# A change to a kernel

A Trainium2 kernel in raw Bass for eight cores. Each change is traced through the code before it is run; then its result is given, and at the end why.

## The inputs

From the reference program:

~~~python
D_MODEL = 1024
BATCH = 1
SEQ = 1024
DEPTH = 2
CHUNK = 64
N_EVEN = (DEPTH + 1) // 2
N_ODD = DEPTH // 2
D_FF = 4 * D_MODEL
RMS_EPS = 1e-6
RET_WIDTH = D_MODEL // 2
RET_HEADS = 4
RET_HEAD_DIM = RET_WIDTH // RET_HEADS
RET_ROPE_BASE = 10000.0
GN_EPS = 1e-5
POOL_WIDTH = D_MODEL - RET_WIDTH
POOL_WINDOWS = (2, 4, 8, 16)
POOL_GROUPS = len(POOL_WINDOWS)
POOL_GROUP_DIM = POOL_WIDTH // POOL_GROUPS
AB_IN_WIDTH = 4 * RET_WIDTH + POOL_WIDTH
AB_OUT_WIDTH = RET_WIDTH + POOL_WIDTH
ATT_HEADS = 16
ATT_HEAD_DIM = D_MODEL // ATT_HEADS
LEFT_CHUNKS = 8
BAND = (LEFT_CHUNKS + 1) * CHUNK
REL_CLIP = 128
N_REL = 2 * REL_CLIP + 1
NEG_INF = -1e30
kernel_name = "hybrid_retention_pool_chunkattn_trunk"
_drawn_inputs = setup_inputs
def setup_inputs(seed: int = 0) -> dict:
    key = jax.random.key(seed)
    ks = jax.random.split(key, 16)
    f32 = jnp.float32
    def nrm(k, shape, scale):
        return jax.random.normal(k, shape, f32) * scale
    return {
        "x": nrm(ks[0], (BATCH, SEQ, D_MODEL), 1.0),
        "mix_norm": 1.0 + nrm(ks[1], (DEPTH, D_MODEL), 0.05),
        "ffn_norm": 1.0 + nrm(ks[2], (DEPTH, D_MODEL), 0.05),
        "w_ffn_in": nrm(ks[3], (DEPTH, D_MODEL, D_FF), D_MODEL ** -0.5),
        "w_ffn_out": nrm(ks[4], (DEPTH, D_FF, D_MODEL), D_FF ** -0.5),
        "ab_w_in": nrm(ks[5], (N_EVEN, D_MODEL, AB_IN_WIDTH), D_MODEL ** -0.5),
        "ab_gn_gain": 1.0 + nrm(ks[6], (N_EVEN, RET_WIDTH), 0.05),
        "ab_w_pool": nrm(ks[7], (N_EVEN, POOL_GROUPS, POOL_GROUP_DIM, POOL_GROUP_DIM), POOL_GROUP_DIM ** -0.5),
        "ab_pool_scale": 1.0 + nrm(ks[8], (N_EVEN, POOL_WIDTH), 0.1),
        "ab_w_out": nrm(ks[9], (N_EVEN, AB_OUT_WIDTH, D_MODEL), AB_OUT_WIDTH ** -0.5),
        "c_w_qkv": nrm(ks[10], (N_ODD, D_MODEL, 3 * D_MODEL), D_MODEL ** -0.5),
        "c_rel_bias": nrm(ks[11], (N_ODD, ATT_HEADS, N_REL), 0.5),
        "c_w_out": nrm(ks[12], (N_ODD, D_MODEL, D_MODEL), D_MODEL ** -0.5),
        "final_norm": 1.0 + nrm(ks[13], (D_MODEL,), 0.05),
    }
def setup_inputs(seed=0):
    import zlib
    import numpy as np
    out = dict(_drawn_inputs(seed))
    spreads = {}
    factors = {'ab_gn_gain': 2.897, 'c_rel_bias': 2.669}
    for name, (base, spread) in spreads.items():
        noise = np.random.default_rng([zlib.crc32(name.encode()), seed]).standard_normal(out[name].shape)
        drawn = base * np.exp(spread * noise) if base else spread * noise
        out[name] = __import__('jax').numpy.asarray(drawn.astype(out[name].dtype))
    for name, factor in factors.items():
        out[name] = (out[name] * factor).astype(out[name].dtype)
    return out
~~~

## The kernel

This version passes the check below. Parts that the changes do not touch are left out, as marked.

~~~python
from contextlib import ExitStack
import concourse.bass as bass
from concourse import mybir
CORES = 8
P = 128
D = 1024
S = 1024
KT = D // P
OWN = S // CORES
CHUNK = 64
BACK = 8 * CHUNK
WIN = BACK + OWN
PRE = S - WIN
WB, PB = WIN // P, PRE // P
HW = WIN // 2
BANK = 512
RET_HEADS = 4
POOL_WINDOWS = (16, 8, 4, 2)
GROUPS = len(POOL_WINDOWS)
HALO = max(POOL_WINDOWS)
EDGE = max(POOL_WINDOWS)
FB = 4
PAIRS = 8
DH = 64
TURNED = ((3, (0, 1)), (5, (2, 3)), (6, (4, 5)), (7, (6,)), (None, (7,)))
TURNED_IN = {g: i for i, (g, _) in enumerate(TURNED)}
OUT1 = [(j, half) for j in range(KT // 2 - 2) for half in (0, 1)] + [
    (j, half) for half in (0, 1) for j in (KT // 2 - 2, KT // 2 - 1)]
RMS_EPS = 1e-6
GN_EPS = 1e-5
MASKED = -1e30
RET_TURN = 5
WARM_UP = 9
KB = PB + WB - 1
U_V0 = 0
U_K0 = U_V0 + KT // 2
U_HEAD = U_K0 + RET_HEADS
U_OUT0 = U_HEAD + 3 * RET_HEADS
U_MLP0 = U_OUT0 + KT
U_K1 = U_MLP0 + 2 * KT * FB
U_VQ = U_K1 + 1
U_K1B = U_VQ + 2 * KT
U_OUT1 = U_K1B + PAIRS - 1
# ... lines 44 to 51 stand in the diff
LAST_PARTS = ((0,), (1, 2))
Y_CUT = 384
AHEAD = 5
IN1 = [(j, p) for js in ((0, 1), *((j,) for j in range(2, 2 * FB))) for ps in ((0, 1), (2, 3)) for j in js for p in ps]
IN1_END = [max(n for n, (i, _) in enumerate(IN1) if i == j) for j in range(2 * FB)]
HIDDEN_TURN, HIDDEN_HI = 4, 5
C_K0 = 0
C_HEAD = C_K0 + RET_HEADS
C_OUT0 = C_HEAD + 3 * RET_HEADS
C_MLP0 = C_OUT0 + KT
C_K1 = C_MLP0 + KT * FB
PAIRS_FB = KT // 2
PRODUCTS = 7 * PAIRS_FB
SUMS = ("M5", "M7", "M6", "M3")
MINUS = ("M6", "M7", "M4")
HALF_SLOTS = 2 * SLOTS
EARLY = HALF_SLOTS - 1
def product_order():
    order = []
    for j in range(PAIRS_FB - 1):
        order += [(j, "M1"), (j, "M5"), (j, "M2")] + [(j - 1, "M4")] * (j > 0) + [(j, "M6"), (j, "M3"), (j, "M7")]
    j = PAIRS_FB - 1
    return order + [(j, "M1"), (j, "M5"), (j - 1, "M4"), (j, "M6"), (j, "M2"), (j, "M7"), (j, "M3"), (j, "M4")]
ORDER = product_order()
AT = {jm: x for x, jm in enumerate(ORDER)}
T_ID = 0
T_GN = T_ID + P
T_PS = T_GN + RET_HEADS
T_CNT = T_PS + GROUPS
T_KD = T_CNT + GROUPS * WB * EDGE
T_ALL = T_KD + RET_HEADS * KB
F32 = mybir.dt.float32
F32R = mybir.dt.float32r
ALU = mybir.AluOpType
ACT = mybir.ActivationFunctionType
AX = mybir.AxisListType
class Chain:
    def __init__(self, eng, sem):
        self.eng, self.sem, self.k = eng, sem, 0
    def link(self, ins):
        ins.then_inc(self.sem, 1)
        self.k += 1
        self.eng.wait_ge(self.sem, self.k)
def is_up(u):
    return U_MLP0 <= u < U_K1 and (u - U_MLP0) // KT % 2 == 0
def whole(n):
    return sum(not is_up(u) for u in range(n))
def places(first, more, skip_up=False):
    free, made, taken, products = [(i, None, N_UNITS) for i in range(first)], first, [], []
    for u in range(N_UNITS):
        if skip_up and is_up(u):
            if (u - U_MLP0) % KT == 0:
                for x in range(0, PRODUCTS, 2):
                    place, before, times = free.pop(0)
                    products += [(2 * place + half, before) for half in (0, 1)]
                    free.append((place, ("product", len(products) - 1), times - 1))
            taken.append((None, None))
            continue
        new = more.get(u, [])
        free = [(made + i, None, times) for i, times in enumerate(new)] + free
        made += len(new)
        place, before, times = free.pop(0)
        taken.append((place, before))
# ... lines 115 to 121 stand in the diff
    return 1 if LAND[u][1] is None else landing(LAND[u][1]) + 1
def halves(x):
    return x.rearrange("p (c n) -> p c n", c=2)
def trunk(nc, weights, x_in, gains_in, small, rot, decay, w_pool, bias_in, gain_in, out):
    with ExitStack() as ctx:
        def sb(name, shape, dt=F32):
            return ctx.enter_context(nc.sbuf_tensor(name, shape, dt))
        def sem(name):
            return ctx.enter_context(nc.semaphore(name))
        def place():
            return (nc.sbuf_base + 31) // 32 * 32
        def alias(name, shape, dt, offset):
            return nc.alloc_sbuf_tensor_at(name, shape, dt, offset=offset)
        x_at = place()
        X = sb("X", [P, KT, WIN])
        g_at = place()
        G_hi = sb("G_hi", [P, KT, HALO + WIN], F32R)
        G_lo = sb("G_lo", [P, KT, HALO + WIN], F32R)
        a_at = place()
        A_hi = sb("A_hi", [P, KT, WIN], F32R)
        A_lo = sb("A_lo", [P, KT, WIN], F32R)
        raw = sb("raw", [P, RAW, D])
        W_hi = sb("W_hi", [P, SLOTS, D], F32R)
        W_lo = sb("W_lo", [P, SLOTS, D], F32R)
        R = sb("R", [P, S])
        T = sb("T", [P, T_ALL])
# ... lines 148 to 154 stand in the diff
        KD = sb("KD", [P, RET_HEADS * KB])
        v_sum = sb("v_sum", [P, (PB + WB) * RET_HEADS])
        row = sb("row", [P, 4 * 2 * PAIRS])
# ... lines 158 to 166 stand in the diff
            return M[:, at:at + n]
        ident = T[:, T_ID:T_ID + P]
        Gp_hi = alias("Gp_hi", [P, KT, PRE], F32R, a_at)
        Gp_lo = alias("Gp_lo", [P, KT, PRE], F32R, a_at + 4 * KT * PRE)
        Xf = X[:, :, :].rearrange("p k n -> p (k n)")
        V0 = [Xf[:, BANK * b:BANK * (b + 1)] for b in range(PB + WB)]
        def a_lo(name, k, n):
            return alias(name, [P, n], F32, a_at + 4 * WIN * (KT + k))
        k_tok = a_lo("k_tok", 3, KB * P)
        kp = alias("kp", [P, PRE], F32, a_at + 4 * (WIN * (KT + 3) + KB * P))[:, :]
        state = [a_lo(f"state{h}", k, WB * P) for h, k in enumerate((5, 2, 6, 7))]
        cos, sin = m(0, S), m(1024, S)
        kT = [m(2048 + WIN * h, WIN) for h in range(RET_HEADS)]
        TR = m(4608, S)
        qT, q_dec, gate, sg, O, sq, probs = (m(5632 + WIN * i, WIN) for i in range(7))
        XP = m(5632, KT * PRE).rearrange("p (k n) -> p k n", k=KT)
        dec = m(10112, RET_HEADS * 2 * P)
        HWIN = HALO + WIN
        tok, summed = m(11136, HWIN), [m(11792, HWIN), TR[:, 0:HWIN]]
        pooled_y = m(12448, WIN)
        SQ = [TR, m(11136, S)]
        T_hi = alias("T_hi", [P, 3, PAIRS_FB, HW], F32R, m_at)
        T_lo = alias("T_lo", [P, 3, PAIRS_FB, HW], F32R, m_at + 4 * 3 * PAIRS_FB * HW)
        c_at = 6 * PAIRS_FB * HW
        c1 = [m(c_at + WIN * i, WIN) for i in (0, 1)]
        c2 = [m(c_at + WIN * (2 + i), WIN) for i in (0, 1)]
        SQ1, SS2 = [m(12160 + WIN * i, WIN) for i in (0, 1)], m(0, WIN)
        scaled = [m(c_at + WIN * (4 + i), WIN) for i in (0, 1)]
        diff, diff_g, b22_g, *t_sum = (m(c_at + WIN * 4 + HW * i, HW) for i in range(6))
        V1 = alias("V1", [P, WB, D], F32, a_at)
        ks_at = a_at + 4 * WB * D
        K_s = [[alias(f"K_s{i}{a}", [P, WIN], F32R, ks_at + 4 * WIN * (2 * i + a)) for a in (0, 1)] for i in (0, 1)]
        K_lo = [alias(f"K_lo{i}", [P, WIN], F32R, ks_at + 4 * WIN * (4 + i)) for i in (0, 1)]
        XT = m(0, D)
        Q_s = [alias(f"Q_s{a}", [P, PAIRS, P], F32R, m_at + 4 * (1024 + D * a)) for a in (0, 1)]
        Q_tok = O_tok = m(3072, D)
        AT_hi = alias("AT_hi", [P, KT, P], F32R, m_at + 4 * 4096)
        AT_lo = alias("AT_lo", [P, KT, P], F32R, m_at + 4 * 5120)
        prob = [m(6144 + WIN * i, WIN) for i in (0, 1)] + [
            alias(f"prob{i}", [P, WIN], F32, ks_at + 4 * WIN * (4 + i))[:, :] for i in (2, 3)]
        PT = [m(7424 + WIN * a, WIN) for a in (0, 1)]
        gain_row = m(8704, D)
        K_in = m(9728, WIN)
        bias = [m(10368 + WIN * i, WIN) for i in range(4)] + [Xf[:, D * IN_X:D * IN_X + WIN]]
        NBIAS = len(bias)
        N_hi = alias("N_hi", [P, KT, P], F32R, m_at + 4 * 1024)
        N_lo = alias("N_lo", [P, KT, P], F32R, m_at + 4 * 2048)
        h_relu = [m(6144 + BANK * i, BANK) for i in (0, 1)]
        h_sq = [m(7168 + BANK * i, BANK) for i in (0, 1)]
        Y = m(10752, D)
        XG = m(11776, D)
        XS = [m(9728 + BANK * i, BANK) for i in (0, 1)]
        H_hi = alias("H_hi", [P, KT * FB, P], F32R, g_at)
        H_lo = alias("H_lo", [P, KT * FB, P], F32R, g_at + 4 * KT * FB * P)
        more = [[alias(f"more{i}{lo}", [P, D], F32R, a_at + 4 * D * at) for lo, at in enumerate(pair)]
                for i, pair in enumerate(((WB, WB + 1), (0, 1), (2, 3), (WB + 2, WB + 3), (4, WB + 4)))]
        in_g_hi = alias("in_g_hi", [P, IN_G_SLOTS, D], F32R, g_at)
        in_g_lo = alias("in_g_lo", [P, IN_G_SLOTS, D], F32R, g_at + 4 * IN_G_SLOTS * D)
        in_g = alias("in_g", [P, ONCE + IN_G, D], F32, g_at + 8 * IN_G_SLOTS * D)
        def landed_at(u):
            n = LAND[u][0]
# ... lines 228 to 233 stand in the diff
        def raw_quarter(u, second):
            return landed_at(u).rearrange("p (m two c) -> p two m c", two=2, c=P)[:, second]
        def product_w(x, lo):
            at = BANK * (HALF_SPLIT[x][0] % 2)
            return (W_hi, W_lo)[lo][:, HALF_SPLIT[x][0] // 2, at:at + BANK]
        def blocks4(x):
            return x.rearrange("p (m c) -> p m c", c=P)
        def product_raw(fb, j, name):
            u1, u2 = up_units(fb, j)
            if name == "M5":
                return blocks4(sum5[:, :])
            return raw_quarter(u2 if name in ("M7", "M4") else u1, name in ("M2", "M3", "M4"))
        def up_units(fb, j):
            u = U_MLP0 + 2 * KT * fb + 2 * j
            return u, u + 1
        def up_bank(j, of):
            return ((4, 5, 6), (7, 2, 3))[j % 2][of]
        def up_ps(j, of):
            return PS[:, up_bank(j, of), 0:HW]
        def w_part(u, lo):
            n = SPLIT[u][0]
            if n < SLOTS:
                return (W_hi, W_lo)[lo][:, n, :]
            n -= SLOTS
# ... lines 258 to 264 stand in the diff
        x_again = [sem(f"x_again{i}") for i in (0, 1)]
        const_landed, const_set, rot_landed = sem("const_landed"), sem("const_set"), sem("rot_landed")
        gains_landed, first_landed, first_lo = sem("gains_landed"), sem("first_landed"), sem("first_lo")
        gp_hi, gp_ready = sem("gp_hi"), sem("gp_ready")
        dec_landed, wp_landed = sem("dec_landed"), sem("wp_landed")
        g_hi, g_ready, sq_ready, ss_added = sem("g_hi"), sem("g_ready"), sem("sq_ready"), sem("ss_added")
        stat_done, ss_ready, sd_ready, inv_ready = sem("stat_done"), sem("ss_ready"), sem("sd_ready"), sem("inv_ready")
        spread_done, r_ready = sem("spread_done"), sem("r_ready")
        v_done, v_read = sem("v_done"), sem("v_read")
        k_rot, k_turned, k_decayed = sem("k_rot"), sem("k_turned"), sem("k_decayed")
        state_done, state_ready = sem("state_done"), sem("state_ready")
        q_rot, q_decayed, gate_sg = sem("q_rot"), sem("q_decayed"), sem("gate_sg")
        score_done, p_ready, pv_done = sem("score_done"), sem("p_ready"), sem("pv_done")
        o_squared, gn_sd = sem("o_squared"), sem("gn_sd")
        gn_inv, o_scaled, ret_turned, gn_done = sem("gn_inv"), sem("o_scaled"), sem("ret_turned"), sem("gn_done")
        head_hi, head_ready = sem("head_hi"), sem("head_ready")
        pooled, mix_done, pool_hi, pool_ready = sem("pooled"), sem("mix_done"), sem("pool_hi"), sem("pool_ready")
        a_hi, a_ready = sem("a_hi"), sem("a_ready")
        v1_done, v1_read, q1_read = sem("v1_done"), sem("v1_read"), sem("q1_read")
        q1_turned, qs_hi, qs_ready = sem("q1_turned"), sem("qs_hi"), sem("qs_ready")
        x_turned, xt_copied = sem("x_turned"), sem("xt_copied")
        k1_hi, k1_ready = sem("k1_hi"), sem("k1_ready")
        bias_landed = [sem(f"bias_landed{i}") for i in range(NBIAS)]
        s_done, negm_ready, exp_done, share_ready = sem("s_done"), sem("negm_ready"), sem("exp_done"), sem("share_ready")
        pt_done, pt_ready, o_done, o_ready = sem("pt_done"), sem("pt_ready"), sem("o_done"), sem("o_ready")
        ot_done, at_hi, at_ready = sem("ot_done"), sem("at_hi"), sem("at_ready")
        xt_added, xt_sq, xt_sd, xt_inv, xg_ready = (
            sem("xt_added"), sem("xt_sq"), sem("xt_sd"), sem("xt_inv"), sem("xg_ready"))
        up_hi, up_ready, up_done, up_sum = sem("up_hi"), sem("up_ready"), sem("up_done"), sem("up_sum")
        q_kept, r_kept, u_kept, q_read = sem("q_kept"), sem("r_kept"), sem("u_kept"), sem("q_read")
        c12_made, c22_made, c21_made, x_made = sem("c12_made"), sem("c22_made"), sem("c21_made"), sem("x_made")
        diff_made, first_hi, first_ready = sem("diff_made"), sem("first_hi"), sem("first_ready")
        diff_scaled, b22_scaled, b2_hi, b2_ready = sem("diff_scaled"), sem("b22_scaled"), sem("b2_hi"), sem("b2_ready")
        t_made, t_hi, t2_ready, t3_ready, t4_ready = (
            sem("t_made"), sem("t_hi"), sem("t2_ready"), sem("t3_ready"), sem("t4_ready"))
        n_turned, n_hi, n_ready = sem("n_turned"), sem("n_hi"), sem("n_ready")
        h_relued, h_squared, h_turned = sem("h_relued"), sem("h_squared"), sem("h_turned")
        h_hi, h_ready = sem("h_hi"), sem("h_ready")
        gain_landed, out_landed = sem("gain_landed"), sem("out_landed")
        y_ready = [sem("y_ready0"), sem("y_ready1")]
        dve_step, act_step = sem("dve_step"), sem("act_step")
        block = ctx.enter_context(nc.Block())
        def pair_of(c):
            return 2 * (c % 2)
        def window_of(c):
            return PS[:, pair_of(c):pair_of(c) + 2, 0:HW]
        def value_bank(half, b):
            return ((2, 3, 4, 0, 1), (5, 2, 3, 4, 0))[half][b]
        V1_UNITS = [(U_VQ + KT * half + 2 * j, half, j) for half in (0, 1) for j in range(KT // 2)]
        def o_ps(n):
            return PS[:, 5, HW:HW + DH] if n % 2 == 0 else PS[:, 7, P:P + DH] if n < 2 * PAIRS - 3 else PS[:, 3, 0:DH]
        def ot_ps(i):
            pairs = TURNED[i][1]
            return PS[:, 4 if i == len(TURNED) - 1 else 2, 0:P * len(pairs)], slice(pairs[0], pairs[-1] + 1)
        def turned_at(k):
            return PS[:, (2, 3, 6, 7)[k % 4], P * (k // 4):P * (k // 4 + 1)]
        PT_PS = PSf[:, 6 * BANK:6 * BANK + WIN]
        @block.sync
        def _(sp):
            def unit(u):
                place, before = LAND[u]
                if before is not None and is_up(before):
                    fb, n = divmod(before - U_MLP0, 2 * KT)
                    sp.wait_ge(up_ready, PRODUCTS * fb + AT[n // 2, ("M3", "M4")[n % 2]] + 1)
                elif before is not None:
                    sp.wait_ge(w_lo, whole(before + 1))
                elif u >= U_IN_G:
# ... lines 332 to 337 stand in the diff
                    sp.dma_start(raw[:, 0, 0:BANK], weights[0, :, 0:BANK]).then_inc(first_landed, 16)
                sp.dma_start(XP[:, k, :], x_in[k, :, 0:PRE]).then_inc(xp_landed[k], 16)
                sp.dma_start(X[:, k, :], x_in[k, :, PRE:S]).then_inc(x_landed[k], 16)
                if k == 0:
                    sp.dma_start(raw[:, 0, BANK:D], weights[0, :, BANK:D]).then_inc(raw_landed[0], 16)
                elif k % 2 == 0:
                    unit(k // 2)
            for u in range(KT // 2, N_UNITS):
                unit(u)
            for half, cols in enumerate((slice(0, Y_CUT), slice(Y_CUT, D))):
                sp.wait_ge(y_ready[half], 1)
                sp.dma_start(out[:, cols], Y[:, cols]).then_inc(out_landed, 16)
            sp.wait_ge(out_landed, 32)
        @block.gpsimd
        def _(pool):
# ... lines 353 to 359 stand in the diff
                pool.dma_start(X[:, k, :], x_in[k, :, PRE:S]).then_inc(x_again[k // 4], 16)
            pool.wait_ge(r_ready, 3)
            for n in range(2 * PAIRS):
                if n >= NBIAS:
                    pool.wait_ge(negm_ready, n - NBIAS + 1)
                elif n == NBIAS - 1:
                    pool.wait_ge(xt_copied, 2)
                pool.dma_start(bias[n % NBIAS], bias_in[n]).then_inc(bias_landed[n % NBIAS], 16)
                if n == NBIAS - 1:
                    pool.dma_start(gain_row, gain_in).then_inc(gain_landed, 16)
        @block.tensor
        def _(pe):
            def passes(u, hi, lo):
                return (w_part(u, 0), hi), (w_part(u, 0), lo), (w_part(u, 1), hi)
            def col_unit(u, c, hi, lo, first=HALO, width=HW, order=range(KT), ready=None, before={}, prior=False):
                pe.wait_ge(w_lo, whole(u + 1))
                if c < 2:
                    pe.wait_ge(v_read, 5 + c)
                else:
                    pe.wait_ge(unit_read, c - 1)
                for n, k in enumerate(order):
                    if n in before:
                        before[n]()
                    if ready is not None:
                        pe.wait_ge(*ready(k))
                    for i, (w, x) in enumerate(passes(u, hi, lo)):
                        for half in (0, 1):
                            last = pe.matmul(PS[:, pair_of(c) + half, 0:width], w[:, P * k:P * (k + 1)],
                                             x[:, k, first + width * half:first + width * (half + 1)],
                                             start=(n == 0 and i == 0), stop=(n == KT - 1 and i == 2))
                        if prior:
                            x = Gp_hi if x is hi else Gp_lo
                            last = pe.matmul(PS[:, 4 + c % 2, 0:PRE], w[:, P * k:P * (k + 1)], x[:, k, :],
                                             start=(n == 0 and i == 0), stop=(n == KT - 1 and i == 2))
                last.then_inc(unit_done, 1)
            def row_tile(to, u, kk, hi, lo, start, stop):
                cols = slice(BANK * kk, BANK * (kk + 1))
                for i, (x, w) in enumerate(((hi, 0), (lo, 0), (hi, 1))):
                    last = pe.matmul(to, x, w_part(u, w)[:, cols], start=start and i == 0, stop=stop and i == 2)
                return last
            def spread(at, cols):
                for b in range(cols.shape[1]):
                    last = pe.transpose(PSf[:, at + P * b:at + P * (b + 1)], cols[:, b:b + 1].to_broadcast([P, P]), ident)
                return last
            def norm_sums(v, blocks, bank=6):
                pe.wait_ge(ss_added, KT * (v + 1))
                for b in range(blocks):
                    at = bank * BANK + P * b
                    last = pe.transpose(PSf[:, at:at + P], (SS2 if v == 2 else R)[:, P * b:P * (b + 1)], ident)
                last.then_inc(stat_done, 1)
            def norm_spread(v, blocks, bank=6):
                pe.wait_ge(inv_ready, v + 1)
                spread(bank * BANK, R_tok[:, 0:blocks]).then_inc(spread_done, 1)
            def wide(to, w, x):
                for c in range(0, WIN, BANK):
                    n = min(BANK, WIN - c)
                    last = pe.matmul(PSf[:, to * BANK + c:to * BANK + c + n], w, x[:, c:c + n], start=True, stop=True)
                return last
            def turn_keys(h):
                pe.wait_ge(k_rot, h + 1)
                if h:
                    pe.wait_ge(state_ready, h)
                for b in range(KB):
                    of = kp[:, P * b:P * (b + 1)] if b < PB else kT[h][:, P * (b - PB):P * (b - PB + 1)]
                    last = pe.transpose(PSf[:, 6 * BANK + P * b:6 * BANK + P * (b + 1)], of, ident)
                last.then_inc(k_turned, 1)
            def states(h):
                pe.wait_ge(k_decayed, h + 1)
                for b in range(KB):
                    at = 6 * BANK + P * max(0, b - PB + 1)
                    last = pe.matmul(PSf[:, at:at + P], k_tok[:, P * b:P * (b + 1)], V0[b][:, P * h:P * (h + 1)],
                                     start=(b == 0 or b >= PB), stop=(b >= PB - 1))
                last.then_inc(state_done, 1)
            def retention(h):
                def block(x, b):
                    return x[:, P * b:P * (b + 1)]
                pe.wait_ge(q_rot, h + 1)
                if h:
                    pe.wait_ge(gn_done, h)
                for b in range(WB):
# ... lines 440 to 458 left out
            def pool_product(i):
                if i == 0:
                    pe.wait_ge(wp_landed, 16)
                pe.wait_ge(pooled, i + 1)
                wide(6, WP[:, P * i:P * (i + 1)], pooled_y).then_inc(mix_done, 1)
# ... lines 464 to 511 left out
            for n in range(KT):
                col_unit(U_OUT0 + n, C_OUT0 + n, A_hi, A_lo, first=0, order=(0, 1, 2, 4, 5, 6, 3, 7),
                         ready=mixed if n == 0 else None, before={4: lambda: pool_product(GROUPS - 1)} if n == 0 else {})
# ... lines 515 to 533 left out
            for fb in range(FB):
# ... lines 535 to 567 left out
                if fb == 0:
                    pe.wait_ge(r_ready, 2)
# ... lines 570 to 590 left out
            for u, half, j in V1_UNITS:
# ... lines 592 to 608 left out
                if j == 0 and half == 0:
                    pe.wait_ge(r_ready, 3)
# ... lines 611 to 619 left out
            def key_tiles(g, ks):
                u = U_K1B + g - 1
# ... lines 622 to 635 left out
            def out_tile(j, half, kk):
                u, k = U_OUT1 + OUT1.index((j, half)), 2 * j + kk
# ... lines 638 to 656 left out
            def scores1(g, a):
# ... lines 658 to 663 left out
                if g:
# ... lines 665 to 667 left out
                    elif g - 2 in TURNED_IN:
# ... lines 669 to 705 left out
            for g in range(PAIRS):
# ... lines 707 to 723 left out
                elif g < PAIRS - 1:
# ... lines 725 to 776 left out
        def _(act):
# ... lines 778 to 783 left out
            def split_product(x):
# ... lines 785 to 788 left out
                if name == "M1":
                    act.wait_ge(raw_landed[LAND[u1][0]], 16 * landing(u1))
                elif name == "M4":
                    act.wait_ge(raw_landed[LAND[u2][0]], 16 * landing(u2))
                elif name in SUMS:
# ... lines 794 to 796 left out
            def split(u):
                if u >= N_UNITS:
                    return
                act.wait_ge(raw_landed[LAND[u][0]], 16 * landing(u))
# ... lines 801 to 803 left out
                elif u >= U_MORE_SLOTS:
                    act.wait_ge(o_done, 2 * PAIRS)
                elif u >= U_KEYS_SLOT:
                    act.wait_ge(s_done, 2 * PAIRS)
                elif u >= U_IN_G_SLOTS:
                    act.wait_ge(unit_done, whole(U_OUT1))
# ... lines 810 to 814 left out
            def norm_root(v, blocks):
                act.wait_ge(ss_ready, v + 1)
                act.activation(sd_tok[:, 0:blocks], ss_tok[:, 0:blocks], ACT.Sqrt, bias=eps[:, 0:1],
                               scale=1.0 / D).then_inc(sd_ready, 1)
            def norm_factor(v, width, bank=6, func=ACT.Copy):
                act.wait_ge(spread_done, v + 1)
                act.activation(R[:, 0:width], PSf[:, bank * BANK:bank * BANK + width], func).then_inc(r_ready, 1)
# ... lines 822 to 841 left out
            def decay_keys(h):
                act.wait_ge(k_turned, h + 1)
                if h == 0:
                    act.wait_ge(r_ready, 1)
# ... lines 846 to 898 left out
            for k in range(KT):
                ahead(U_OUT0, k)
                if k == 0:
                    pool_split(GROUPS - 1)
# ... lines 903 to 931 left out
            for fb in range(FB):
                for i, (j, name) in enumerate(ORDER):
# ... lines 934 to 953 left out
                    elif i in (PRODUCTS - 4, PRODUCTS - 2):
# ... lines 955 to 994 left out
            act.wait_ge(r_ready, 3)
# ... lines 996 to 1023 left out
            split(U_K1B + 2)
# ... lines 1025 to 1027 left out
            split(U_K1B + 3)
            exp(0)
            exp(1)
            for g in range(PAIRS):
                if g + 2 < PAIRS:
                    keys_hi(g + 2)
                if g + 3 < PAIRS:
# ... lines 1035 to 1037 left out
                    split(U_K1B + g + 4)
# ... lines 1039 to 1041 left out
                else:
                    i = U_OUT1 + 2 + 3 * (g + 3 - PAIRS)
# ... lines 1044 to 1076 left out
            def hidden_hi(j):
                act.wait_ge(h_turned, j + 1)
                act.wait_ge(w_lo, whole(U_IN_G + IN_G + ONCE))
# ... lines 1080 to 1103 left out
            act.activation(fin[:, 4:5], fin[:, 3:4], ACT.Sqrt, bias=eps[:, 0:1], scale=1.0 / D).then_inc(xt_sd, 1)
# ... lines 1105 to 1108 left out
        def _(dve):
            link = Chain(dve, dve_step).link
            def split(u):
                if u >= N_UNITS:
# ... lines 1113 to 1132 left out
            def inverse_root(v, blocks):
# ... lines 1134 to 1136 left out
                dve.wait_ge(r_ready, v + 1)
# ... lines 1138 to 1148 left out
            for k in range(KT):
# ... lines 1150 to 1154 left out
                if k == 0:
                    split_first(1, raw_landed[0], w_lo)
# ... lines 1157 to 1308 left out
            def split_product(x):
# ... lines 1310 to 1316 left out
                if name == "M1":
                    for u in up_units(fb, j):
                        dve.wait_ge(raw_landed[LAND[u][0]], 16 * landing(u))
# ... lines 1320 to 1331 left out
                elif name == "M2":
# ... lines 1333 to 1370 left out
            for k in range(KT):
                ahead(U_OUT0, k)
                if k == 0:
                    pool_low(GROUPS - 1)
# ... lines 1375 to 1387 left out
            for fb in range(FB):
                for i, (j, name) in enumerate(ORDER):
# ... lines 1390 to 1411 left out
                    elif i in (PRODUCTS - 4, PRODUCTS - 2):
# ... lines 1413 to 1421 left out
                for k in range(KT):
                    ahead(u, k)
                    if fb == 0 and k == 0:
                        dve.wait_ge(r_ready, 2)
# ... lines 1426 to 1436 left out
            def keys_in(g):
                dve.wait_ge(unit_done, whole((U_K1 if g == 0 else U_K1B + g - 1) + 1))
# ... lines 1439 to 1494 left out
            split(U_K1B + 2)
# ... lines 1496 to 1498 left out
            split(U_K1B + 3)
# ... lines 1500 to 1502 left out
            for g in range(PAIRS):
# ... lines 1504 to 1511 left out
                if g + 3 < PAIRS:
                    split(U_K1B + g + 4)
# ... lines 1514 to 1517 left out
                if g + 2 == PAIRS:
                    split(U_OUT1 + 4)
# ... lines 1520 to 1522 left out
                else:
                    split(U_OUT1 + {5: 2, 6: 5, 7: 8}[g])
                output(2 * g + 1)
                if PAIRS - 3 <= g < PAIRS - 1:
                    split(U_OUT1 + {5: 3, 6: 6}[g])
            outputs_lo(len(TURNED) - 1)
            def residual(half):
                cols = slice(BANK * half, BANK * (half + 1))
                dve.wait_ge(unit_done, whole(U_OUT1 + OUT1.index((KT // 2 - 1, half)) + 1))
# ... lines 1532 to 1562 left out
            for n in range(2 * KT * FB):
# ... lines 1564 to 1566 left out
                if n == KT * FB + 8:
                    dve.wait_ge(xt_sq, 2)
                    link(dve.tensor_tensor(stat[:, 2:3], stat[:, 0:1], stat[:, 1:2], ALU.add))
                    link(dve.tensor_scalar(stat[:, 2:3], stat[:, 2:3], 1.0 / D, RMS_EPS, ALU.mult, ALU.add))
# ... lines 1571 to 1581 left out
            dve.tensor_scalar(Y[:, Y_CUT:D], XG[:, Y_CUT:D], fin[:, 5:6], None, ALU.mult).then_inc(y_ready[1], 1)
def _col(w):
    return list(w.reshape(KT, P, -1, P).transpose(2, 1, 0, 3).reshape(-1, P, D))
def _rows(w, half):
    return list(w[:, BANK * half:BANK * (half + 1)].reshape(-1, 2, P, BANK).transpose(0, 2, 1, 3).reshape(-1, P, D))
# ... lines 1587 to 1611 left out
def kernel(x, mix_norm, ffn_norm, w_ffn_in, w_ffn_out, ab_w_in, ab_gn_gain, ab_w_pool, ab_pool_scale, ab_w_out,
# ... lines 1613 to 1623 left out
    groups = np.arange(GROUPS)[::-1]
# ... lines 1625 to 1632 left out
    units += _col(ab_w_out[0].reshape(KT, P, D)[made].reshape(D, D))
    for fb in range(FB):
        cols = slice(fb * D, (fb + 1) * D)
        units += _col(w_ffn_in[0][:, cols]) + _col(w_ffn_out[0][cols])
    keys = _col(w_qkv[:, D:2 * D])
    units += keys[:1]
    for half in (0, 1):
        for v, q in zip(_rows(w_qkv[:, 2 * D:], half), _rows(w_qkv[:, :D], half)):
# ... lines 1641 to 1649 left out
    assert len(weights) == N_UNITS
# ... lines 1651 to 1656 left out
    padded = np.concatenate([np.zeros((S - OWN, D), np.float32), x[0]])
    shared = {
# ... lines 1659 to 1661 left out
        "w_pool": ab_w_pool[0][groups].transpose(1, 0, 2).reshape(P, GROUPS * P),
        "gain_in": np.broadcast_to(final_norm, (P, D)),
# ... lines 1664 to 1666 left out
    for core in range(CORES):
        rot, cnt, seen = _core_tables(core)
        small = np.concatenate(
            [np.eye(P, dtype=np.float32)]
            + [ab_gn_gain[0].reshape(RET_HEADS, P).T, ab_pool_scale[0].reshape(GROUPS, P)[groups].T, cnt, key_decay],
# ... lines 1672 to 1680 left out
    names = ("weights", "x_in", "gains_in", "small", "rot", "decay", "w_pool", "bias_in", "gain_in")
    args = [nc.dram_tensor(name, maps[0][name].shape, F32, kind="ExternalInput").ap() for name in names]
    out = nc.dram_tensor("out", (OWN, D), F32, kind="ExternalOutput").ap()
# ... lines 1684 to 1686 left out
~~~

## The check

Each version is built for the chip and then run in the instruction-level simulator with its race detector on. The run must end, and the outputs must be finite and agree with the reference within bounds. A version can fail by a data race, a semaphore race, a deadlock, NaN or inf, wrong values, a read of memory that it has not written, or a refusal by the build. The simulator fills memory that was never written with NaN and refuses most reads of bytes that still belong to an earlier tile.

## Change 1, to the kernel above

~~~diff
--- before.py
+++ after.py
@@ -44,8 +44,8 @@
 U_IN1 = U_OUT1 + KT
 U_BACK1 = U_IN1 + KT * FB
 N_UNITS = U_BACK1 + KT * FB
-RAW, IN_X, IN_G, ONCE = 4, 4, 2, 4
-U_IN_X, U_IN_G = U_K1B + 4, U_OUT1 + 6
+RAW, SPARE, IN_X, IN_G, ONCE = 4, 2, 4, 2, 4
+U_SPARE, U_IN_X, U_IN_G = U_VQ + 4, U_K1B + 4, U_OUT1 + 6
 SLOTS, IN_G_SLOTS, MORE_SLOTS = 3, 2, 4
 U_IN_G_SLOTS, U_KEYS_SLOT, U_MORE_SLOTS = U_OUT1 + 2, U_IN1 + 2, U_IN1 + 3
 PARTS = ((0, BANK), (BANK, BANK // 2), (BANK + BANK // 2, BANK // 2))
@@ -115,7 +115,7 @@
         if times > 1:
             free.append((place, u, times - 1))
     return (taken, products) if skip_up else taken
-LAND = places(RAW, {U_IN_X: IN_X * [N_UNITS], U_IN_G: IN_G * [N_UNITS] + ONCE * [1]})
+LAND = places(RAW, {U_SPARE: SPARE * [N_UNITS], U_IN_X: IN_X * [N_UNITS], U_IN_G: IN_G * [N_UNITS] + ONCE * [1]})
 SPLIT, HALF_SPLIT = places(SLOTS, {U_IN_G_SLOTS: IN_G_SLOTS * [2], U_KEYS_SLOT: [N_UNITS],
                                    U_MORE_SLOTS: MORE_SLOTS * [N_UNITS]}, skip_up=True)
 def landing(u):
@@ -148,7 +148,8 @@
         gains = sb("gains", [P, 4 * KT])
         warm = sb("warm", [P, P])
         eps = sb("eps", [P, 2])
-        WP = sb("WP", [P, GROUPS * P])
+        spare = sb("spare", [P, D])
+        WP, sum5 = spare[:, 0:GROUPS * P], spare[:, D - BANK:D]
         R_tok = sb("R_tok", [P, PB + WB])
         ss_tok = sb("ss_tok", [P, PB + WB])
         sd_tok = sb("sd_tok", [P, PB + WB])
@@ -158,9 +159,8 @@
         stat = sb("stat", [P, 8])
         gn_stat = sb("gn_stat", [P, 3 * WB + 1])
         fin = sb("fin", [P, 8])
-        sum5 = sb("sum5", [P, BANK])
         m_at = place()
-        M = sb("M", [P, 13440])
+        M = sb("M", [P, 13824])
         PS = ctx.enter_context(nc.psum_tensor("PS", [P, 8, BANK], F32))
         PSf = PS[:, :, :].rearrange("p b n -> p (b n)")
         def m(at, n):
@@ -228,6 +228,9 @@
             if n < RAW:
                 return raw[:, n, :]
             n -= RAW
+            if n < SPARE:
+                return (spare[:, :], m(12800, D))[n]
+            n -= SPARE
             if n < IN_X:
                 return Xf[:, D * n:D * (n + 1)]
             return in_g[:, (n - IN_X - IN_G) % (IN_G + ONCE), :]
@@ -258,7 +261,7 @@
             if n < IN_G_SLOTS:
                 return (in_g_hi, in_g_lo)[lo][:, n, :]
             return more[n - IN_G_SLOTS][lo][:, :]
-        raw_landed = [sem(f"raw_landed{i}") for i in range(RAW + IN_X + IN_G + ONCE)]
+        raw_landed = [sem(f"raw_landed{i}") for i in range(RAW + SPARE + IN_X + IN_G + ONCE)]
         w_hi, w_lo, unit_done, unit_read = sem("w_hi"), sem("w_lo"), sem("unit_done"), sem("unit_read")
         x_landed = [sem(f"x_landed{i}") for i in range(KT)]
         xp_landed = [sem(f"xp_landed{i}") for i in range(KT)]
@@ -332,6 +335,8 @@
                     sp.wait_ge(unit_done, whole(U_OUT1))
                 elif u >= U_IN_X:
                     sp.wait_ge(xt_copied, 2)
+                elif u >= U_SPARE:
+                    sp.wait_ge(r_ready, 3)
                 sp.dma_start(landed_at(u), weights[u]).then_inc(raw_landed[place], 16)
             for k in range(KT):
                 if k == 0:
@@ -353,7 +358,7 @@
             pool.wait_ge(x_landed[KT - 1], 16)
             pool.dma_start(T[:, :], small).then_inc(const_landed, 16)
             pool.dma_start(M[:, 0:2 * S], rot).then_inc(rot_landed, 16)
-            pool.dma_start(WP[:, :], w_pool).then_inc(wp_landed, 16)
+            pool.dma_start(WP, w_pool).then_inc(wp_landed, 16)
             pool.dma_start(dec, decay).then_inc(dec_landed, 16)
             pool.wait_ge(pv_done, WB * RET_HEADS)
             for k in range(KT):
~~~

### Trace

1. The diff, hunk by hunk.
   - Constants: `SPARE = 2` and `U_SPARE = U_VQ + 4`.
   - `LAND`: two permanent landing places appear at `U_SPARE`.
   - Tensors: `WP` and `sum5` become halves of a new `spare` [P, 1024]. `M` grows from 13440 to 13824 columns.
   - `landed_at`: two new addresses, `spare[:, :]` and `m(12800, D)`.
   - `raw_landed`: two more semaphores.
   - `unit` on SP: a new branch, `sp.wait_ge(r_ready, 3)`.
   - Pool: the `w_pool` DMA now writes the view `WP`.

2. Unit numbers. KT = 8 gives U_K0 = 4, U_HEAD = 8, U_OUT0 = 20, U_MLP0 = 28, U_K1 = 92, U_VQ = 93, U_K1B = 109, U_OUT1 = 116, U_IN1 = 124, U_BACK1 = 156, N_UNITS = 188. So U_SPARE = 97, U_IN_X = 113 and U_IN_G = 122.

3. The place allocator. Until unit 96 only places 0 to 3 rotate. At u = 97, `free` is prefixed with (4, None) and (5, None) and `made` becomes 6. Unit 97 takes place 4 and unit 98 takes place 5, both with `before` None. At 113, places 6 to 9 arrive; at 122, places 10 to 15. The semaphore list has 4+2+4+2+4 = 16 entries, indices 0 to 15, so the index holds.

4. Does `landed_at` map the old places as before? For place 6, n becomes 2 and then 0, which is `Xf[:, 0:1024]`; place 9 gives Xf index 3. Place 10 gives n = 4, and (4-6)%6 = 4. Place 11 gives 5, and places 12 to 15 give 0 to 3. These are the slots used before the change. Closed by that arithmetic.

5. Space. The tensor list is fully visible, so bytes per partition can be added.
   - X 20480, G 2·20992 = 41984, A 2·20480 = 40960, raw 16384, W 24576, R 4096: 148480.
   - WIN = 640, PRE = 384, WB = 5, PB = 3, KB = 7. T_ALL = 128+4+4+320+28 = 484, so T is 1936: 150416.
   - gains 128, warm 512, eps 8, spare 4096, three token tensors 96, KD 112, v_sum 128, row 256, stat 32, gn_stat 64, fin 32: 155880.
   - M is 55296: 211176, and about 56 more with rounding to 32.
   
   The Trainium skill's SBUF page gives about 208 KiB usable, 212992 bytes. It fits with roughly 1.7 KiB left. `spare` replaces 2048 + 2048 bytes exactly; only M's 1536 bytes are new.

6. The views. `WP` covers columns 0 to 511 and `sum5` covers 512 to 1023, so the two are disjoint. `WP[:, P * i:P * (i + 1)]` and `blocks4(sum5[:, :])` still index [P, 512] views. The `w_pool` DMA writes 512 columns of float32 from a [P, 512] source. All these operands keep their types.

7. Can unit 97's landing in `spare` hit a live `WP` or `sum5`? The last `pool_product(GROUPS - 1)` sits inside the first OUT0 column unit. The M5 sums belong to the first MLP. The only printed producer of `r_ready` is `norm_factor`, and v = 2 is its third call, waiting on `spread_done` 3, which follows `ss_added` for the norm after that MLP. The sum over the MLP output needs every up product. The old readers are therefore behind `r_ready` 3.

8. Could the new SP wait form a cycle? SP has issued units up to 96 when it blocks. `r_ready` 3 needs the first MLP, whose last unit is 91. With three split slots, splitting unit 97 into a full-size slot waits for an earlier occupant, around unit 94, while PE waits for `r_ready` 3 inside the j = 0, half = 0 trip, which handles units 93 and 94. The exact position of the ACT and DVE splits around `norm_factor(2)` is in left-out lines. Nothing printed makes a split of 97 precede `r_ready` 3, so no cycle is shown.

9. Who else lives in `m(12800, D)`, columns 12800 to 13823?
   - `pooled_y`, 12448 to 13087: pooling, first layer, earlier than `r_ready` 3.
   - `SQ1[1]`, 12800 to 13439: squares of the norm sums; `ss_added` precedes the factor.
   - The product temporaries: c_at = 7680, and the last is 7680+2560+1920 = 12160, below the range.
   - `XG`, 11776 to 12799: ends exactly at the boundary.
   - `Y`, 10752 to 11775: clear.
   - `bias`: `m(10368 + WIN * i, WIN)` for i in 0 to 3. Slot 0 is 10368 to 11007, slot 1 to 11647, slot 2 to 12287, slot 3 is 12288 to 12927.
   
   Slot 3 shares columns 12800 to 12927 with the new landing place: 128 float32 columns, 512 bytes in each partition.

10. Are the two writers ordered? Pool executes `pool.wait_ge(r_ready, 3)`, then for n = 0, 1, 2, 3 issues `pool.dma_start(bias[n % NBIAS], bias_in[n])`. NBIAS is 5, so n = 3 takes neither the `negm_ready` branch (n >= 5) nor the `xt_copied` branch (n == 4). The DMA of `bias_in[3]` into 12288 to 12927 waits for nothing beyond `r_ready` 3. SP, for u = 98, has `before` None and is below U_IN_X, so it takes `sp.wait_ge(r_ready, 3)` and issues `sp.dma_start(landed_at(98), weights[98])` into 12800 to 13823. Both are released by the same event, from different queues, and neither waits for `bias_landed[3]` or `raw_landed[5]` of the other. The Trainium skill's DMA page says that nothing orders DMAs across engines except waiting on a completion semaphore. This is an unordered write against write.

11. Does later use repeat the overlap? Place 5 is permanent (times N_UNITS), so later weight units land there, guarded only by `w_lo` of the previous occupant. Bias slot 3 is refilled at n = 8 and n = 13, guarded by `negm_ready` 4 and 9. Those guards concern different consumers. Whichever write lands second also spoils the other tenant: weights in 128 bias columns, or bias values in unit 98's weights. Those values would be finite and wrong, yet the unordered accesses come first.

12. Weighing. Space fits, the allocator and index arithmetic hold, and the `spare` half is covered by `r_ready` 3. The `m(12800, D)` half collides with `bias[3]` on every schedule, because both DMAs hang off the same `r_ready` value. The race detector should meet that before any output comparison. The forecast is a data race between the landing of unit 98 and the load of bias 3.

Verdict before the run: it fails with a data race (chance of passing: 3 in 100).

### Result

The version failed with a data race.

~~~text
RaceCondition: Single-core race (core 0)
WRITE(M) without proper synchronization with prior op WRITE(M) that updates raw_landed5 to 16, but this WRITE only waited on raw_landed5 >= 0. Both are SDMA packets (numbered per (queue, engine) ring, over the whole run, in the order their producers registered them): prior is packets on HWDGE queue of SP (qSPDynamicHW) engines 0,1,2,3,4,5,6,7,8,9,10,11,12,13,14,15 (#115 on engine 0); current is packets on SWDGE queue 0 (qPoolDynamic) engines 0,1,2,3,4,5,6,7,8,9,10,11,12,13,14,15 (#15 on engine 0): different DMA queues, and nothing but a waited semaphore orders packets across queues. Remedy: wa [cut]
Prior Instruction I-302 :  SP DMACopy wait:S[r_ready]>=3 out=[dt.float32@M_set+12800:[[13824, 128], [1, 1024]]] in=[dt.float32@weights_set+12845056:[[1024, 128], [1, 1024]]] queue=qSPDynamicHW mode=Copy oob_is_err=True cce_op=AluOpType.bypass single_packet=False ant_dge_precooked=True  update:S[raw_landed5]+=16
Current Instruction I-506 :  PL DMACopy out=[dt.float32@M_set+12288:[[13824, 128], [1, 640]]] in=[dt.float32@bias_in_set+245760:[[640, 128], [1, 640]]] queue=qPoolDynamic mode=Copy oob_is_err=True cce_op=AluOpType.bypass single_packet=False ant_dge_precooked=False  update:S[bias_landed3]+=16
~~~

## Trying a fix

Steps 9 and 10 found it: I-302 is unit 98's landing at M column 12800, raising raw_landed5; I-506 loads bias 3 into 12288 to 12927, raising bias_landed3. Permanent place 5 needs columns outside the bias slots: 12928 to 13951, which end M at 13952.

~~~diff
--- before.py
+++ after.py
@@ -161,5 +161,5 @@
         fin = sb("fin", [P, 8])
         m_at = place()
-        M = sb("M", [P, 13824])
+        M = sb("M", [P, 13952])
         PS = ctx.enter_context(nc.psum_tensor("PS", [P, 8, BANK], F32))
         PSf = PS[:, :, :].rearrange("p b n -> p (b n)")
@@ -230,5 +230,5 @@
             n -= RAW
             if n < SPARE:
-                return (spare[:, :], m(12800, D))[n]
+                return (spare[:, :], m(12928, D))[n]
             n -= SPARE
             if n < IN_X:
~~~

Place 5 starts where bias slot 3 ends, above XG and Y; the older tenants pooled_y and SQ1 are finished before r_ready 3. M gains 512 bytes per partition, bringing step 5's sum to 211688, about 1.2 KiB under the limit with rounding. The failed run already reached r_ready 3, so that wait is no deadlock. A left-out user of the tail or a later fault in the new place rotation remains possible but unlikely. Chance of passing: 87 in 100.

The patched version passed the check.

The run confirms that place 5 at 12928 to 13951 has no reported conflict and that the widened `M` builds; the patched version was not run on a chip. Moving the place cures the fault and adds no wait. It gives up 512 more bytes per partition and no part of the change. That `SQ1` and `pooled_y` are finished before `r_ready` 3 rests partly on left-out lines. The printed aliases show no other place to mend.

## Why change 1 failed

The deciding rule is that a waited completion semaphore orders two DMAs on different queues, and the queues themselves do not; the Trainium skill's page on DMA bandwidth and descriptors gives it. Before the change no weight unit landed in `M`, so bias slot 3 had no weight tenant beside it and needed no such wait. A chip would be harmed too: the shared bytes keep whichever write lands last, spoiling either the bias or the weights.

The trace in hindsight. Steps 9 and 10 decided it, and both hold.

Step 5's total recounts to 211176 bytes before rounding, and the repair's extra 512 bytes still fit. Step 8 rested on left-out lines for the splits around `norm_factor(2)`. Step 7 inferred the order of the M5 sums from left-out loops. The patched version keeps the SP wait and the `spare` half, so the result settles both doubts for the simulator: no deadlock, and no reported collision with `WP` or `sum5`. It also settles the space question, since the larger `M` builds.

To carry over. When a hand-placed buffer is added inside a shared arena, compute its column range against every alias alive from its first landing, including the last slot of each rotating group, and name the semaphore that orders each DMA into it with every access that overlaps it.
